# A change to a kernel

A Trainium2 kernel in raw Bass. Each change is traced through the code before it is run; then its result is given, and at the end why.

## The inputs

From the reference program:

~~~python
D_MODEL = 2048
BATCH = 1
SEQ = 256
DEPTH = 1
DEC_BATCH = 8
DEC_SEQ = 1
PAST_LEN = 2048
PAGE_SIZE = 128
S5_WIDTH = D_MODEL // 2
S5_GROUP = 16
S5_GROUPS = S5_WIDTH // S5_GROUP
S5_STATE = 64
HG_WIDTH = D_MODEL // 2
HG_HEAD_DIM = 128
HG_HEADS = HG_WIDTH // HG_HEAD_DIM
HG_CHUNK = 64
SPLIT_SIZES = (S5_WIDTH, HG_WIDTH, HG_WIDTH, HG_WIDTH, HG_WIDTH, D_MODEL, D_MODEL)
IN_COLS = sum(SPLIT_SIZES)
SPLIT_POINTS = tuple(np.cumsum(SPLIT_SIZES)[:-1].tolist())
N_GROUPS = 4
EXPERTS_PER_GROUP = 8
N_EXPERTS = N_GROUPS * EXPERTS_PER_GROUP
TOP_K = 2
D_EXPERT = 256
PLE_DIM = 256
DEEPNORM_ALPHA = (2 * DEPTH) ** 0.25
DEEPNORM_BETA = (8 * DEPTH) ** -0.25
LN_EPS = 1e-5
RMS_EPS = 1e-6
DT_MIN = 1e-3
DT_MAX = 1e-1
kernel_name = "s5_hgrn2_gated_parallel_hiermoe_decoder_step"
F32 = jnp.float32
~~~

The reference program's inputs, by name, type and shape:

~~~text
x_prompt: float32 [1, 256, 2048]
x_sample: float32 [8, 1, 2048]
p_prompt: float32 [1, 1, 256, 256]
p_sample: float32 [1, 8, 1, 256]
state_s5_re: float32 [1, 8, 64, 64]
state_s5_im: float32 [1, 8, 64, 64]
state_hgrn: float32 [1, 8, 8, 128, 128]
w_in: float32 [1, 2048, 9216]
s5_lambda_re: float32 [1, 64, 64]
s5_lambda_im: float32 [1, 64, 64]
s5_log_dt: float32 [1, 64]
s5_b_re: float32 [1, 64, 64, 16]
s5_b_im: float32 [1, 64, 64, 16]
s5_c_re: float32 [1, 64, 16, 64]
s5_c_im: float32 [1, 64, 16, 64]
s5_d: float32 [1, 1024]
s5_w_glu: float32 [1, 1024, 1024]
hg_lower_bounds: float32 [1, 1024]
hg_norm_gain: float32 [1, 128]
w_branch_a: float32 [1, 1024, 2048]
w_branch_b: float32 [1, 1024, 2048]
w_out: float32 [1, 2048, 2048]
ln1_gain: float32 [1, 2048]
ln1_bias: float32 [1, 2048]
w_group_router: float32 [1, 2048, 4]
b_group_router: float32 [1, 4]
w_expert_router: float32 [1, 2048, 32]
b_expert_router: float32 [1, 32]
w_exp_gate: float32 [1, 32, 2048, 256]
w_exp_up: float32 [1, 32, 2048, 256]
w_exp_down: float32 [1, 32, 256, 2048]
w_ple_proj: float32 [1, 256, 2048]
w_ple_gate: float32 [1, 2048, 2048]
ln2_gain: float32 [1, 2048]
ln2_bias: float32 [1, 2048]
~~~

## The kernel

This version passes the check below. Parts that the changes do not touch are left out, as marked.

~~~python
from contextlib import ExitStack
import numpy as np
import concourse.bass as bass
from concourse import mybir
F32 = mybir.dt.float32
F32R = mybir.dt.float32r
I32 = mybir.dt.int32
U32 = mybir.dt.uint32
ALU = mybir.AluOpType
ACT = mybir.ActivationFunctionType
AX_X = mybir.AxisListType.X
P = 128
D = 2048
KD = D // P
T = 256
NB = 8
NT = T + NB
# ... lines 18 to 21 left out
HEADS, HEAD = 8, 128
HG = 4
# ... lines 24 to 29 stand in the diff
PAIRS = [[2 * g, 2 * g + 1] for g in range(NEXP // 2)]
QUADS = [[WIDE + 4 * g + i for i in range(4)] for g in range((NEXP - WIDE) // 4)]
PLANS = [[[0, 1, 2, 3], [4, 5, 6, 7]] + QUADS[:2] + PAIRS[4:6] + QUADS[2:]] + [PAIRS] * 4
BLOCKS = [[[0, 1], [2, 3], [4, 5], [6, 7], [8]]] + [[[2 * b, 2 * b + 1] for b in range(len(PAIRS) // 2)]] * 4
# ... lines 34 to 39 left out
TOK = [(0, 128), (128, 128), (256, 8)]
NORM_ORDER = (2, 0, 1)
# ... lines 42 to 48 stand in the diff
    c[:, C_ID:C_ID + 128] = np.eye(128)
    c[:, C_LT:C_LT + 128] = r[:, None] < r[None, :]
    c[:, C_IO:C_IO + 128] = r[None, :]
    c[:, C_MJ:C_MJ + 4] = (r[:, None] // 32) == np.arange(4)
    c[:, C_MC:C_MC + 2] = ((r[:, None] // 16) % 2) == np.arange(2)
# ... lines 54 to 59 stand in the diff
            (s // (2 * w) == t // (2 * w)) & (s // w % 2 == 0) & (t // w % 2 == 1))
    return c
RD = 4
RH = 2
BLK_IN, BLK_GLU, BLK_BB, BLK_BA, BLK_O, BLK_END = 0, 18, 20, 24, 28, 32
N_IN, N_GLU, N_BB, N_BA, N_O, N_END = 0, 72, 76, 84, 92, 108
# ... lines 66 to 70 left out
def build(nc, t, outs):
# ... lines 72 to 74 left out
    R_XT = R_CONST + 17920
    R_Z = R_XT + KD * NT * 4
    ZSZ = KW * NT * 4
    R_GAB = R_Z + 5 * ZSZ
    R_RAW = R_GAB + 2 * KD * NT * 4
    R_HI = R_RAW + RD * 8192
    R_AR = R_HI + RH * 8192
    assert R_AR + 59776 <= end
    used_const = [R_CONST]
    def at(name, off, shape, dt=F32):
        return nc.alloc_sbuf_tensor_at(name, shape, dt, offset=off)
# ... lines 86 to 93 left out
    ident = const("ident", [P, 128])
# ... lines 95 to 102 left out
    masks = const("masks", [P, 8, 128])
# ... lines 104 to 118 left out
    stats = const("stats", [P, 3, 4, 6])
    mv = const("mv", [P, 3, 2])
    rstd = const("rstd", [P, 3])
    nmr = const("nmr", [P, 3])
    XT = at("XT", R_XT, [P, KD, NT])
    U = at("U", R_Z, [P, KW, NT])
    Q = at("Q", R_Z + ZSZ, [P, KW, NT])
    FG = at("FG", R_Z + 2 * ZSZ, [P, KW, NT])
    IV = at("IV", R_Z + 3 * ZSZ, [P, KW, NT])
    G = at("G", R_Z + 4 * ZSZ, [P, KW, NT])
# ... lines 129 to 138 left out
    BBT = at("BBT", R_AR + 32768, [P, 2, KW, 128])
    CT = at("CT", R_AR + 40960, [P, 2, KW, 128])
# ... lines 141 to 189 left out
    MH = at("MH", R_Z + ZSZ, [P, KD, NT], F32R)
    ML = at("ML", R_Z + 3 * ZSZ, [P, KD, NT], F32R)
# ... lines 192 to 198 left out
    atok = at("atok", R_Z, [P, 3, D])
# ... lines 200 to 205 left out
    SelT = at("SelT", R_AR + 47104, [P, 2, NT], F32R)
    outh = at("outh", R_AR + 16384, [P, 2, 512], F32R)
# ... lines 208 to 214 stand in the diff
    combg = at("combg", masks_at + 3072, [P, 2])
    ln2 = at("ln2", R_Z + 24576, [P, 2, D])
    ln2row = at("ln2row", finT_at, [16, 256])
    rowhi = at("rowhi", xs_at, [16, 256], F32R)
    rowlo = at("rowlo", xs_at + 1024, [16, 256], F32R)
# ... lines 220 to 225 stand in the diff
    wall = at("wall", R_AR + 47264, [P, 2, 36])
    diag = at("diag", sigtmp_at, [P, 2, NT])
# ... lines 228 to 272 left out
    with ExitStack() as ctx:
        def sem(name):
            return ctx.enter_context(nc.semaphore(name))
        bank = [ctx.enter_context(nc.psum_tensor(f"bank{n}", [P, 512], F32)) for n in range(8)]
        s_const, s_id, s_vec = sem("const_loaded"), sem("identity_loaded"), sem("vectors_loaded")
        s_mask = sem("level_masks_loaded")
        s_x = [sem("x_quarter0_loaded"), sem("x_quarter1_loaded"), sem("x_right_loaded")]
        s_par, s_bc = sem("s5_params_loaded"), sem("s5_bc_loaded")
# ... lines 281 to 287 stand in the diff
        sig_ready = sem("sigmoid_ready")
        misc_ready = sem("side_bank_ready")
# ... lines 290 to 310 left out
        h_fin, h_done = sem("hg_final"), sem("hg_done")
# ... lines 312 to 317 stand in the diff
        logT_done, logT_read = sem("logits_summed"), sem("logits_copied")
# ... lines 319 to 327 left out
        m_used = sem("expert_chunk_used")
        silu_done, hid_done, hidT_done = sem("silu_done"), sem("hidden_done"), sem("hidden_transposed")
        out_high, out_low = sem("expert_out_high"), sem("expert_out_low")
        f_var, f_sq, f_out = sem("final_variance"), sem("final_deviation"), sem("final_ready")
        y_out = sem("y_stored")
# ... lines 333 to 375 left out
        misc = {}
# ... lines 377 to 383 left out
        def next_block(rnd, g):
            blk, half, last = block_of(rnd, g)
            return blk + 1 if last and blk + 1 < len(BLOCKS[rnd]) else None
        m_at, m_size = {}, []
# ... lines 388 to 401 left out
        for rnd, plan in enumerate(PLANS):
            for g, experts in enumerate(plan):
                for s in range(4):
                    for i in range(len(experts)):
                        m_at["g", rnd, g, s, i] = len(m_size)
                        m_size.append(32)
                    if rnd == 0 and g in PLE_AT:
                        ple_places(PLE_AT[g], PLE_SLICE.get(s, ()))
# ... lines 410 to 417 stand in the diff
            h = [i for i, (n0, n1) in enumerate(pieces(rnd, g)) if n0 <= nb < n1][0]
            eng.wait_ge(m_used, m_at["d", rnd, g, h, len(PLANS[rnd][g]) - 1] + 1)
# ... lines 420 to 425 left out
        def side_read(eng, name):
            n, b, use = misc[name]
            eng.wait_ge(misc_read[b], use)
        def summed(eng, blk, m):
            if m < 3:
                eng.wait_ge(acc_ready, 3 * blk + m + 1)
                return
            for b0, n0, kqs in ((BLK_O, N_O, 4), (BLK_BA, N_BA, 2), (BLK_BB, N_BB, 2),
                                (BLK_GLU, N_GLU, 2), (BLK_IN, N_IN, 4)):
                if blk >= b0:
                    eng.wait_ge(chunk_used, n0 + kqs * (blk - b0 + 1))
# ... lines 437 to 439 left out
        def _(pe):
            ring = [4, 5, 6, 7]
            def side(name):
                b = ring[0]
                ring.append(ring.pop(0))
                uses[b] += 1
                misc[name] = (len(misc), b, uses[b])
                if uses[b] > 1:
                    pe.wait_ge(misc_read[b], uses[b] - 1)
                return bank[b]
            def stored(name):
                side_read(pe, name)
            def mm(out, w, x, start, stop):
                return nc.tensor.matmul(out, w, x, start=start, stop=stop)
# ... lines 454 to 517 left out
            def hgrn(hg, p):
# ... lines 519 to 538 left out
                if p in range(8):
# ... lines 540 to 543 left out
                    for hp in range(2):
# ... lines 545 to 547 left out
                        for q in range(4):
                            hh, c = 2 * hp + q // 2, q % 2
                            cs = slice(c * 128, (c + 1) * 128)
# ... lines 551 to 692 left out
            def dense(n0, n1, blk0, kqs, xh, xl, after=None, parts=(0, 0)):
                for n in range(n0, n1):
                    kq, blk = (n - n0) % kqs, blk0 + (n - n0) // kqs
# ... lines 696 to 744 left out
            def logits_by_token():
                b = side("log")
                pe.wait_ge(logT_read, 1)
                for tt, (t0, tn) in enumerate(TOK):
                    last = nc.tensor.transpose(b[0:tn, tt * 36:(tt + 1) * 36], logT[:, t0:t0 + tn],
                                               ident[0:36, 0:36])
# ... lines 751 to 757 stand in the diff
                for tt, (t0, tn) in enumerate(TOK):
                    cs = slice(tt * FIXED, (tt + 1) * FIXED)
                    for s in range(tt):
                        mm(b[0:tn, cs], ones[:, 0:tn], memn[:, s, 0:FIXED], s == 0, False)
                    mm(b[0:tn, cs], lowtri[0:tn, 0:tn], memn[0:tn, tt, 0:FIXED], tt == 0, True)
                for tt, (t0, tn) in enumerate(TOK):
                    last = mm(b[:, 3 * FIXED:3 * FIXED + NEXP], ones[0:tn, :], memn[0:tn, tt], tt == 0, tt == 2)
                last.then_inc(misc_ready, 1)
            def counts():
                b = side("rank")
                pe.wait_ge(oh_ready, 3)
                for tt, (t0, tn) in enumerate(TOK):
                    cs = slice(tt * NEXP, (tt + 1) * NEXP)
# ... lines 771 to 778 left out
            def banks_free(m):
                if downs[0]:
                    pe.wait_ge(out_low, 4 * downs[0] - 3 + m)
# ... lines 782 to 785 left out
            def ple_gate(cb, kq):
                c = m_at["pg", cb, kq]
                m_landed(pe, c)
                if cb == 0 and kq == 0:
                    pe.wait_ge(ht_done, KD)
                for m in range(4):
# ... lines 792 to 798 stand in the diff
                last.then_inc(m_used, 1)
            def ple_projection(cb):
                c = m_at["pp", cb]
                m_landed(pe, c)
# ... lines 803 to 809 stand in the diff
                last.then_inc(m_used, 1)
                ples[0] += 1
            def ple_tokens(cb):
                pe.wait_ge(ple_mul, 4 * cb + 4)
                for tt, (t0, tn) in enumerate(TOK):
                    b = side(("ple", cb, tt))
# ... lines 816 to 832 left out
            def slots(rnd, g):
                ne = len(PLANS[rnd][g])
                blk, half, _ = block_of(rnd, g)
# ... lines 836 to 870 left out
            def scatter(rnd, g, nb):
                if nb == 0:
                    stored(("st", rnd, g))
                pe.wait_ge(out_low, 4 * (first_group[rnd] + g) + nb + 1)
                for tt, (t0, tn) in enumerate(TOK):
# ... lines 876 to 881 stand in the diff
                blk, place_in_block, _ = block_of(rnd, g)
                if place_in_block == 0 and (rnd, g) != (0, 0):
                    for u in range(5, 8):
                        stored(("ga", rnd, blk, u))
# ... lines 886 to 889 left out
                for s in range(4):
                    slot = [m_at["g", rnd, g, s, i] for i in range(ne)]
                    if (rnd, g) == (0, 0):
                        for u in FIRST_GATHER[s]:
                            gather(0, 0, u)
                        stored(("ga", 0, 0, 2 * s))
                        stored(("ga", 0, 0, 2 * s + 1))
                    for i in range(ne):
                        m_landed(pe, slot[i])
                    for k in range(4):
                        kx = 4 * s + k
# ... lines 901 to 907 stand in the diff
                                last.then_inc(m_used, 1)
                    between(s)
            def down(rnd, g, after=None):
                ne = len(PLANS[rnd][g])
                width = 128 // ne
                stored(("hid", rnd, g))
                for h, (n0, n1) in enumerate(pieces(rnd, g)):
                    if after is not None and h:
                        for nb in range(*pieces(rnd, g)[h - 1]):
                            after(nb)
                    slot = [m_at["d", rnd, g, h, i] for i in range(ne)]
                    for i in range(ne):
                        m_landed(pe, slot[i])
                    for nb in range(n0, n1):
                        banks_free(nb)
                        for j in range(2):
                            for i in range(ne):
# ... lines 925 to 931 stand in the diff
                    for nb in range(*pieces(rnd, g)[-1]):
                        after(nb)
                downs[0] += 1
# ... lines 935 to 941 left out
            def expert_round(rnd):
                groups = len(PLANS[rnd])
# ... lines 944 to 948 left out
                for g in range(groups):
# ... lines 950 to 973 left out
                    if g:
                        down(rnd, g - 1)
                    if rnd == 0 and g in PLE_AT:
                        ple_tokens(PLE_AT[g])
# ... lines 978 to 984 stand in the diff
                    b = side(("row", again, r))
                    for q in range(2):
                        one = pick[:, 2 * r + q:2 * r + q + 1].to_broadcast([16, 128])
# ... lines 988 to 1000 stand in the diff
            def small_inputs():
                with nc.allow_non_contiguous_dma(reason="three short vectors, a feature on each partition"):
                    sp.dma_start(dskip[:, :], t["s5_d"][0].rearrange("(k p) -> p k", p=P)).then_inc(s_vec, 16)
                    sp.dma_start(lbraw[:, :], t["hg_lower_bounds"][0].rearrange("(k p) -> p k", p=P)).then_inc(
                        s_vec, 16)
                    sp.dma_start(gnorm[:, :], t["hg_norm_gain"][0].rearrange("(k p) -> p k", p=P)).then_inc(s_vec, 16)
                for i, n in enumerate(("s5_b_re", "s5_b_im")):
                    sp.dma_start(braw[:, i], t[n][0].rearrange("(t g) n c -> (g n) t c", g=2)).then_inc(s_bc, 16)
                for i, n in enumerate(("s5_c_re", "s5_c_im")):
                    sp.dma_start(craw[:, i], t[n][0].rearrange("(k g) c n -> (g c) k n", g=8)).then_inc(s_bc, 16)
                for i, n in enumerate(("state_s5_re", "state_s5_im")):
                    sp.dma_start(snat[:, i], t[n][0].rearrange("(r b) (t g) n -> (b t) r (g n)", r=2, g=2)).then_inc(
                        s_bc, 16)
                sp.dma_start(lowtri[:, :], cc[:, C_LT:C_LT + 128]).then_inc(s_const, 16)
                sp.dma_start(iota[:, :], cc[:, C_IO:C_IO + 128]).then_inc(s_const, 16)
                sp.dma_start(small[:, :], cc[:, C_MJ:C_MJ + 16]).then_inc(s_const, 16)
            sp.dma_start(ident[:, :], cc[:, C_ID:C_ID + 128]).then_inc(s_id, 16)
            for i, cs in enumerate((slice(0, D // 4), slice(D // 4, D // 2), slice(D // 2, D))):
                sp.dma_start(xtok[:, 0:2, cs], t["x_prompt"][0][:, cs].rearrange("(t p) d -> p t d", p=P)).then_inc(
                    s_x[i], 32)
                sp.dma_start(xtok[0:NB, 2, cs], t["x_sample"].rearrange("b a d -> (b a) d")[:, cs]).then_inc(
                    s_x[i], 16)
            sp.dma_start(dtn[:, :], t["s5_log_dt"][0].rearrange("(t g) -> t g", g=2)).then_inc(s_par, 16)
            for i, n in enumerate(("s5_lambda_re", "s5_lambda_im")):
                sp.dma_start(parnat[:, i, :], t[n][0].rearrange("(t g) n -> t (g n)", g=2)).then_inc(s_par, 16)
            for n in range(N_END):
                if n == 3:
                    small_inputs()
                if n >= RD:
                    sp.wait_ge(chunk_used, n - RD + 1)
                c = chunk(n)
# ... lines 1032 to 1039 stand in the diff
                    sp.wait_ge(chunk_used, N_END - RD + c - 4 + 1)
                else:
                    sp.wait_ge(chunk_used, N_END - RH + c - 8 + 1)
            def ple_load(cb, kqs):
# ... lines 1044 to 1058 stand in the diff
                def expert(g, i):
                    e = plan[g][i]
                    return bass.ds(e if e < FIXED else number[g][i], 1)
                def gate_up_load(g, s):
                    for i in range(len(plan[g])):
                        c = m_at["g", rnd, g, s, i]
# ... lines 1065 to 1082 stand in the diff
                        number[g] = [sp.value_load(order[0:1, e:e + 1], min_val=0, max_val=NEXP - 1)
                                     for e in plan[g]]
# ... lines 1085 to 1088 left out
                    if g:
                        down_load(g - 1)
# ... lines 1091 to 1102 stand in the diff
            with sp.If(more > 0):
                sp.wait_ge(y_out, 80)
# ... lines 1105 to 1107 left out
                sp.wait_ge(y_out, 160)
            sp.wait_ge(y_out, 80)
        @block.gpsimd
        def _(pool):
            def state_view(x, h):
                return x[0, :, h].rearrange("b k v -> k b v")
            for k in range(KD):
                side_read(pool, ("x", k))
                nc.gpsimd.tensor_tensor(XL[:, k, :], XT[:, k, :], XH[:, k, :].bitcast(F32),
                                        ALU.subtract).then_inc(xt_done, 1)
            pool.wait_ge(trig_done, 3)
            for n, w in enumerate(LEVELS[:-1]):
                cr = Pr[:, :, w - 1:w].to_broadcast([P, NST, w])
                ci = Pi[:, :, w - 1:w].to_broadcast([P, NST, w])
                for i, (dst, x, y, op) in enumerate(((Pr, cr, ci, ALU.subtract), (Pi, ci, cr, ALU.add))):
                    tmp = ptmp[:, :, 0:w]
                    new = dst[:, :, w:2 * w]
                    nc.gpsimd.tensor_tensor(tmp, Pr[:, :, 0:w], x, ALU.mult).then_inc(tab_part, 1)
                    nc.gpsimd.tensor_tensor(new, Pi[:, :, 0:w], y, ALU.mult).then_inc(tab_part, 1)
                    pool.wait_ge(tab_part, 4 * n + 2 * i + 2)
                    nc.gpsimd.tensor_tensor(new, tmp, new, op).then_inc(tab_done, 2)
# ... lines 1129 to 1135 stand in the diff
                               finT[:, ri, :]).then_inc(st_out, 16)
            pool.wait_ge(outT, 2)
            for ri in range(2):
                pool.dma_start(outs[5 + ri][0].rearrange("(r b) (t g) n -> (b t) r (g n)", r=2, g=2),
# ... lines 1140 to 1145 left out
            for h in range(HEADS):
                hg, hh = divmod(h, HG)
                pool.wait_ge(h_new, h + 1)
                pool.dma_start(state_view(outs[7], h), stS[:, h % 2]).then_inc(h_sto[h % 2], 16)
                if h + 2 < HEADS:
                    pool.wait_ge(misc_ready, misc[("os", hg, hh)][0] + 1)
# ... lines 1152 to 1157 left out
            pool.wait_ge(chunk_used, N_BB)
            pool.dma_start(ptok[:, 0:2, :], t["p_prompt"][0, 0].rearrange("(t p) c -> p t c", p=P)).then_inc(
                p_ld, 16)
            pool.dma_start(ptok[0:NB, 2, :], t["p_sample"][0].rearrange("b a c -> (b a) c")).then_inc(p_ld, 32)
            pool.wait_ge(chunk_used, N_BA)
# ... lines 1163 to 1173 left out
            for i, n in enumerate(("ln2_gain", "ln2_bias")):
                pool.dma_start(ln2row[8 * i:8 * i + 8, :], t[n][0].rearrange("(r n) -> r n", r=8)).then_inc(ln2_ld, 16)
            pool.wait_ge(chunk_used, N_END)
            nc.gpsimd.memset(hS[:, :, :].bitcast(F32), 0.0).then_inc(zeroed, 1)
# ... lines 1178 to 1188 stand in the diff
                n, b, use = misc[name]
                act.wait_ge(misc_ready, n + 1)
                return bank[b], misc_read[b]
            for k in range(KD):
                b, read = side(("x", k))
                nc.scalar.activation(XH[:, k, :], b[:, 0:NT], ACT.Copy).then_inc(xh_done, 1)
                if k == 7:
                    act.wait_ge(landed[0], 16)
                    nc.scalar.activation(hi[:, 0, :], raw[:, 0, :], ACT.Copy).then_inc(hi_done, 1)
            act.wait_ge(s_par, 48)
            nc.scalar.activation(dtn[:, :], dtn[:, :], ACT.Exp).then_inc(dt_exp, 1)
            def high(n):
                s = split_count(n)
                act.wait_ge(landed[n % RD], 16 * (n // RD + 1))
                if s >= RH:
                    prev = n - RH if n - RH >= N_GLU or n < N_GLU else 4 * SPLIT_IN - RH + (n - N_GLU)
                    act.wait_ge(chunk_used, prev + 1)
                nc.scalar.activation(hi[:, s % RH, :], raw[:, n % RD, :], ACT.Copy).then_inc(hi_done, 1)
            def hgrn(hg, p):
                what, hh = p if isinstance(p, tuple) else (p, None)
                if p == 0:
                    for c in range(2):
                        b, read = side(("v", hg, c))
                        nc.scalar.activation(vtok[:, c].rearrange("p h v -> p (h v)"), b[:, :],
                                             ACT.Copy).then_inc(read, 1)
                    act.wait_ge(h_zero, 2)
                    for name, dst, quads in (("sv", svq, (0, 64)), ("sk", skq, (0, 32))):
                        b, read = side((name, hg))
                        for r0 in quads:
                            nc.scalar.activation(dst[r0:r0 + NB, :], b[0:NB, :], ACT.Copy).then_inc(h_kvh, 1)
                if p == 8:
                    for c in range(2):
                        b, read = side(("k", hg, c))
                        nc.scalar.activation(ktok[:, c].rearrange("p h v -> p (h v)"), b[:, :],
                                             ACT.Copy).then_inc(read, 1)
# ... lines 1224 to 1244 left out
            for c in range(N_GLU):
# ... lines 1246 to 1258 left out
                if c == 5 or c == 6:
                    for ri in range(2):
                        for half in range(2):
                            b, read = side((c, ri, half))
                            dst = (BBT, CT)[c - 5][:, ri, half * 4:half * 4 + 4, :].rearrange("p k n -> p (k n)")
# ... lines 1264 to 1285 left out
                if c % 4 == 3:
                    for m in range(4):
                        J = blk * 4 + m
                        summed(act, blk, m)
                        src = bank[m][:, 0:NT]
# ... lines 1291 to 1295 left out
                        dst = (U, Q, FG, IV, G)[z][:, j] if z < 5 else (
# ... lines 1297 to 1366 left out
            def ple_sigmoid(cb):
                if cb:
                    act.wait_ge(misc_ready, misc["ple", cb - 1, 2][0] + 1)
                for m in range(4):
                    if m < 3:
                        act.wait_ge(ple_sum, 3 * cb + m + 1)
                    else:
                        act.wait_ge(m_used, m_at["pg", cb, 3] + 1)
                    nc.scalar.activation(plebuf[:, m, :], bank[m][:, 0:NT], ACT.Sigmoid).then_inc(ple_sig, 1)
            def slots(rnd, g):
                b, read = side(("st", rnd, g))
                nc.scalar.activation(SelT[:, g % 2, :], b[:, 0:NT], ACT.Copy).then_inc(read, 1)
# ... lines 1379 to 1385 left out
            def gather(rnd, blk, u):
                b, read = side(("ga", rnd, blk, u))
                n = 128 * len(BLOCKS[rnd][blk])
                for k in range(2 * u, 2 * u + 2):
                    cs = slice(k % 2 * 256, k % 2 * 256 + n)
# ... lines 1391 to 1393 left out
            def store(rnd, g):
                for nb in range(4):
                    down_done(act, rnd, g, nb)
                    if nb >= 2:
                        act.wait_ge(misc_ready, misc["sc", rnd, g, nb - 2, 2][0] + 1)
                    elif first_group[rnd] + g:
                        act.wait_ge(misc_ready, misc[("sc", *group_before(rnd, g), nb + 2, 2)][0] + 1)
# ... lines 1401 to 1406 stand in the diff
            def turn(rnd, g):
                b, read = side(("hid", rnd, g))
                nc.scalar.activation(hidT[:, :, :].rearrange("p j s -> p (j s)"), b[:, 0:256], ACT.Copy).then_inc(
                    read, 1)
# ... lines 1411 to 1417 stand in the diff
                    nxt = next_block(rnd, g)
                    early = 6 if nxt is not None else 0
                    if (rnd, g) == (0, groups - 1):
                        act.wait_ge(ln2_ld, 32)
                        act.wait_ge(misc_ready, misc["ple", 3, 2][0] + 1)
                        nc.scalar.activation(pick[:, :], ident[0:16, 0:16], ACT.Copy)
                        nc.scalar.activation(rowhi[:, :], ln2row[:, :], ACT.Copy).then_inc(row_high, 1)
# ... lines 1425 to 1432 left out
                    if (rnd, g) == (0, groups - 1):
# ... lines 1434 to 1436 left out
                    if rnd == 0 and g in PLE_AT:
# ... lines 1438 to 1444 stand in the diff
                    if r == 0:
                        gate_up_done(act, *((4, len(PLANS[4]) - 1) if again else (0, len(PLANS[0]) - 1)))
                    nc.scalar.activation(ln2[:, r // 4, (r % 4) * 512:(r % 4 + 1) * 512], b[:, :],
                                         ACT.Copy).then_inc(read, 1)
            def final_norm(again):
                act.wait_ge(f_var, again + 1)
                nc.scalar.activation(rstd[:, :], rstd[:, :], ACT.Sqrt).then_inc(f_sq, 1)
# ... lines 1452 to 1462 left out
        def _(dve):
            v = nc.vector
            count = [0]
            told = flagf[:, 1:2]
# ... lines 1467 to 1471 left out
            def side(name):
                n, b, use = misc[name]
                dve.wait_ge(misc_ready, n + 1)
                return bank[b], misc_read[b]
# ... lines 1476 to 1557 left out
            def output_matrix():
# ... lines 1559 to 1561 left out
                for ri in range(2):
                    dst = yblk[:, ri].rearrange("p t c -> p (t c)").rearrange("p (k g n) -> p k g n", g=2, n=64)
# ... lines 1564 to 1566 left out
            def last_powers(i, steps):
# ... lines 1568 to 1572 left out
                dst, x, y, op = ((Pr, cr, ci, ALU.subtract), (Pi, ci, cr, ALU.add))[i]
# ... lines 1574 to 1669 left out
            def level(hg, i):
# ... lines 1671 to 1676 left out
                def half(x, u):
# ... lines 1678 to 2036 left out
            def select(rnd, blk):
                plan = PLANS[rnd]
                groups = BLOCKS[rnd][blk]
# ... lines 2040 to 2200 left out
            def ple_add(cb):
                for tt, (t0, tn) in enumerate(TOK):
                    b, read = side(("ple", cb, tt))
                    cs = slice(cb * 512, (cb + 1) * 512)
# ... lines 2205 to 2220 left out
            def scatter(rnd, g, nb):
                for tt, (t0, tn) in enumerate(TOK):
                    b, read = side(("sc", rnd, g, nb, tt))
                    cs = slice(nb * 512, (nb + 1) * 512)
                    v.tensor_tensor(atok[0:tn, tt, cs], atok[0:tn, tt, cs], b[0:tn, :], ALU.add).then_inc(read, 1)
                if nb == 3:
                    for tt in range(3):
                        side_read(dve, ("sc", rnd, g, nb, tt))
            def store(rnd, g, nb):
                dve.wait_ge(out_high, 4 * (first_group[rnd] + g) + nb + 1)
                v.tensor_tensor(outl[:, nb % 2, :], bank[nb][:, :], outh[:, nb % 2, :].bitcast(F32),
                                ALU.subtract).then_inc(out_low, 1)
# ... lines 2233 to 2251 left out
            def expert_round(rnd):
                groups = len(PLANS[rnd])
                if rnd:
# ... lines 2255 to 2260 left out
                    dve.wait_ge(misc_ready, misc["cg", rnd - 1, len(PLANS[rnd - 1]) - 1][0] + 1)
                    select(rnd, 0)
                    select(rnd, 1)
                for g in range(groups):
                    if (rnd, g) == (0, 1):
                        dve.wait_ge(zeroed, 6)
                    if (rnd, g) == (0, groups - 1):
                        dve.wait_ge(row_high, 1)
                        v.tensor_tensor(rowlo[:, :], ln2row[:, :], rowhi[:, :].bitcast(F32),
                                        ALU.subtract).then_inc(row_low, 1)
# ... lines 2271 to 2282 left out
                if rnd == 0:
                    last_give_back(groups - 1)
                else:
                    give_back(rnd, groups - 1)
            tail = sem("final_chain")
            done = [0]
# ... lines 2289 to 2317 stand in the diff
                    final_link(v.bn_aggr(mv[0:tn, tt, :], stats[0:tn, tt, :, :].rearrange("p a b -> p (a b)")))
                dve.wait_ge(tail, done[0])
                for tt, (t0, tn) in enumerate(TOK):
                    last = v.tensor_scalar(rstd[0:tn, tt:tt + 1], mv[0:tn, tt, 1:2], LN_EPS, None, ALU.add)
                    if tt < 2:
                        final_link(last)
                last.then_inc(f_var, 1)
# ... lines 2325 to 2333 stand in the diff
                            if step == 0:
                                v.scalar_tensor_tensor(out=ynorm[0:tn, tt, cs], in0=atok[0:tn, tt, cs],
# ... lines 2336 to 2345 stand in the diff
            more = dve.value_load(flag[0:1, 0:1], min_val=0, max_val=1)
            with dve.If(more > 0):
                for rnd in range(1, len(PLANS)):
# ... lines 2349 to 2354 stand in the diff
        "s5_w_glu", "hg_lower_bounds", "hg_norm_gain", "w_branch_a", "w_branch_b", "w_out", "ln1_gain",
        "ln1_bias", "w_group_router", "b_group_router", "w_expert_router", "b_expert_router", "w_exp_gate",
        "w_exp_up", "w_exp_down", "w_ple_proj", "w_ple_gate", "ln2_gain", "ln2_bias"]
_OUTS = [(1, T, D), (NB, 1, D), (1, 1, 64, 64), (1, 1, 64, 64), (1, 1, HEADS, 128, 128),
         (1, NB, 64, 64), (1, NB, 64, 64), (1, NB, HEADS, 128, 128)]
def kernel(**inputs):
# ... lines 2361 to 2368 left out
    outs = [nc.dram_tensor(f"out_{i}", shape, F32, kind="ExternalOutput").ap() for i, shape in enumerate(_OUTS)]
# ... lines 2370 to 2372 left out
~~~

## The check

Each version is built for the chip and then run in the instruction-level simulator with its race detector on. The run must end, and the outputs must be finite and agree with the reference within bounds. A version can fail by a data race, a semaphore race, a deadlock, NaN or inf, wrong values, a read of memory that it has not written, or a refusal by the build. The simulator fills memory that was never written with NaN and refuses most reads of bytes that still belong to an earlier tile.

## Change 1, to the kernel above

~~~diff
--- before.py
+++ after.py
@@ -24,6 +24,7 @@
 GROUPS, EPG, FE = 4, 8, 256
 NEXP = GROUPS * EPG
 RM = 10
+EXTRA = 2
 FILLERS = (40, 20)
 FIXED = 8
 WIDE = 12
@@ -42,7 +43,8 @@
 LEVELS = [1, 2, 4, 8, 16, 32, 64]
 C_ID, C_LT, C_IO, C_MJ, C_MC, C_MB, C_MQ = 0, 128, 256, 384, 388, 390, 392
 C_MASK = 400
-C_END = C_MASK + 8 * 128
+C_SEL = C_MASK + 8 * 128
+C_END = C_SEL + 128
 def shape_constants():
     r = np.arange(128)
     c = np.zeros((128, C_END), np.float32)
@@ -54,6 +56,7 @@
     c[:, C_MB:C_MB + 2] = (r[:, None] // 64) == np.arange(2)
     c[:, C_MQ:C_MQ + 8] = (r[:, None] % 32) == np.arange(8)
     c[:, C_MASK:C_MASK + 128] = np.eye(128)
+    c[0:NB, C_SEL:C_SEL + 128] = r[None, :] // 16 == np.arange(NB)[:, None]
     for n, w in enumerate(LEVELS):
         s, t = r[:, None], r[None, :]
         c[:, C_MASK + (n + 1) * 128:C_MASK + (n + 2) * 128] = (
@@ -208,7 +211,8 @@
     outl = at("outl", R_AR + 20480, [P, 2, 512], F32R)
     Xg = at("Xg", R_Z + 24576, [P, KD, 256])
     mslot = [at(f"mslot{n}", off, [P, 2048]) for n, off in enumerate(
-        [R_GAB + 8192 * q for q in range(4)] + [R_RAW + 8192 * q for q in range(4)] + [R_HI, R_HI + 8192])]
+        [R_GAB + 8192 * q for q in range(4)] + [R_RAW + 8192 * q for q in range(4)] + [R_HI, R_HI + 8192] +
+        [R_Z + 8192 * (q + 1) for q in range(EXTRA)])]
     gsil = at("gsil", masks_at, [P, FE])
     hid = at("hid", masks_at + 1024, [P, FE])
     hidT = at("hidT", masks_at + 2048, [P, 2, 128])
@@ -220,6 +224,12 @@
     pick = at("pick", fin_at, [16, 16], F32R)
     ynorm = at("ynorm", R_GAB, [P, 3, D])
     logT = at("logT", R_Z + 40960, [36, NT])
+    srows = at("srows", R_AR + 50272, [P, 128])
+    syn = at("syn", R_AR + 50272 + 512, [P, 128])
+    svecs = at("svecs", R_AR + 50272 + 1024, [P, 2, 128])
+    ssel = at("ssel", R_AR + 49216, [NB, 128])
+    sums2 = at("sums2", R_AR + 49216 + 544, [P, 2])
+    sscal = at("sscal", R_AR + 49216 + 512, [NB, 2])
     wrb = at("wrb", R_AR + 43264, [P, KD, 36])
     lnrow = at("lnrow", R_AR + 45568, [KD, 2, 128])
     wsum = at("wsum", R_AR + 46720, [P, 2, 36])
@@ -281,7 +291,7 @@
         ln_ld, p_ld, r_ld, ln2_ld = sem("ln1_loaded"), sem("p_loaded"), sem("router_loaded"), sem("ln2_loaded")
         row_high, row_low = sem("norm_rows_high"), sem("norm_rows_low")
         landed = [sem(f"chunk_landed{s}") for s in range(RD)]
-        m_land = [sem(f"expert_chunk_landed{n}") for n in range(RM)]
+        m_land = [sem(f"expert_chunk_landed{n}") for n in range(RM + EXTRA)]
         hi_done, lo_done, chunk_used = sem("high_done"), sem("low_done"), sem("chunk_used")
         acc_ready = sem("tile_summed")
         acc_read = [sem(f"bank{m}_read") for m in range(4)]
@@ -312,6 +322,8 @@
         hpre, stat_done = sem("h_pre_ready"), sem("stats_taken")
         ln_var, ln_sq, ln_nmr = sem("variance"), sem("deviation"), sem("ln_scalars")
         gained = sem("gained")
+        f_spread, f_turned, f_small = sem("sample_scalars_ready"), sem("sample_rows_spread"), sem("sample_rows_stored")
+        f_vecs = sem("spread_gain_and_bias_loaded")
         norm_act = sem("normalized")
         w_gained, diag_ready = sem("router_weights_scaled"), sem("diagonals_ready")
         ht_mul, ht_done = sem("features_normalized"), sem("features_ready")
@@ -410,8 +422,10 @@
                 if g:
                     down_places(rnd, g - 1)
             down_places(rnd, len(plan) - 1)
+        def lane(c):
+            return c if c < RM + EXTRA else (c - EXTRA) % RM
         def m_landed(eng, c):
-            eng.wait_ge(m_land[c % RM], sum(m_size[x] for x in range(c % RM, c + 1, RM)))
+            eng.wait_ge(m_land[lane(c)], sum(m_size[x] for x in range(c + 1) if lane(x) == lane(c)))
         def gate_up_done(eng, rnd, g):
             eng.wait_ge(m_used, m_at["g", rnd, g, 3, len(PLANS[rnd][g]) - 1] + 1)
         def down_done(eng, rnd, g, nb):
@@ -751,7 +765,7 @@
                 last.then_inc(misc_ready, 1)
             def keep_clock(n):
                 for i in range(n):
-                    mm(bank[0][:, 0:NT], MH[:, i % 4, 0:128], MH[:, i % 4, :], True, True)
+                    mm(bank[0][:, 0:NT], ML[:, i % 4, 0:128], ML[:, i % 4, :], True, True)
             def fixed_counts():
                 b = side("fixed")
                 pe.wait_ge(oh_ready, 2)
@@ -792,7 +806,7 @@
                     if kq == 0:
                         banks_free(m)
                     for k in range(4):
-                        last = mm(bank[m][:, 0:NT], mslot[c % RM][:, k * 512 + m * 128:k * 512 + (m + 1) * 128],
+                        last = mm(bank[m][:, 0:NT], mslot[lane(c)][:, k * 512 + m * 128:k * 512 + (m + 1) * 128],
                                   HT[:, 4 * kq + k], kq == 0 and k == 0, kq == 3 and k == 3)
                     if kq == 3 and m < 3:
                         last.then_inc(ple_sum, 1)
@@ -803,7 +817,7 @@
                 for m in range(4):
                     pe.wait_ge(ple_sig, 4 * cb + m + 1)
                     for k in range(2):
-                        last = mm(bank[m][:, 0:NT], mslot[c % RM][:, k * 512 + m * 128:k * 512 + (m + 1) * 128],
+                        last = mm(bank[m][:, 0:NT], mslot[lane(c)][:, k * 512 + m * 128:k * 512 + (m + 1) * 128],
                                   pT[:, k], k == 0, k == 1)
                     if m < 3:
                         last.then_inc(ple_prod, 1)
@@ -876,6 +890,20 @@
                     b = side(("sc", rnd, g, nb, tt))
                     mm(b[0:tn, :], SelT[:, g % 2, t0:t0 + tn], outh[:, nb % 2, :], True, False)
                     mm(b[0:tn, :], SelT[:, g % 2, t0:t0 + tn], outl[:, nb % 2, :], False, True).then_inc(misc_ready, 1)
+            def last_scatter(g, nb):
+                cs = slice(nb * 512, (nb + 1) * 512)
+                if nb == 0:
+                    stored(("st", 0, g))
+                banks = []
+                for tt, (t0, tn) in enumerate(TOK):
+                    banks.append(side(("sc", 0, g, nb, tt)))
+                    stored(("sc", 0, g - 1, nb, tt))
+                    mm(banks[tt][0:tn, :], ident[0:tn, 0:tn], atok[0:tn, tt, cs], True, False)
+                pe.wait_ge(out_low, 4 * g + nb + 1)
+                for tt, (t0, tn) in enumerate(TOK):
+                    mm(banks[tt][0:tn, :], SelT[:, g % 2, t0:t0 + tn], outh[:, nb % 2, :], False, False)
+                    mm(banks[tt][0:tn, :], SelT[:, g % 2, t0:t0 + tn], outl[:, nb % 2, :], False,
+                       True).then_inc(misc_ready, 1)
             def gate_up(rnd, g, between):
                 ne = len(PLANS[rnd][g])
                 width = 128 // ne
@@ -901,7 +929,7 @@
                         for i in range(ne):
                             rows = slice(width * i, width * (i + 1))
                             x = place_in_block * 128 + width * i
-                            w = mslot[slot[i] % RM].rearrange("p (i k f) -> p k i f", k=4, i=2)
+                            w = mslot[lane(slot[i])].rearrange("p (i k f) -> p k i f", k=4, i=2)
                             last = mm(bank[4][rows, :].rearrange("p (i f) -> p i f", i=2),
                                       Xg[:, kx, x:x + width], w[:, k], kx == 0, kx == 15)
                             if k == 3:
@@ -925,7 +953,7 @@
                                 rows = slice(width * i, width * (i + 1))
                                 at_ = (j * (n1 - n0) + nb - n0) * 512
                                 last = mm(bank[nb][rows, :], hidT[:, j, rows],
-                                          mslot[slot[i] % RM][:, at_:at_ + 512], j == 0, j == 1)
+                                          mslot[lane(slot[i])][:, at_:at_ + 512], j == 0, j == 1)
                                 if nb == n1 - 1 and j == 1:
                                     last.then_inc(m_used, 1)
                 if after is not None:
@@ -978,7 +1006,10 @@
                     turn(rnd, g)
                 for nb in range(4):
                     scatter(rnd, groups - 2, nb)
-                down(rnd, groups - 1, lambda nb: scatter(rnd, groups - 1, nb))
+                if rnd:
+                    down(rnd, groups - 1, lambda nb: scatter(rnd, groups - 1, nb))
+                else:
+                    down(rnd, groups - 1, lambda nb: last_scatter(groups - 1, nb))
             def norm_rows(again):
                 pe.wait_ge(row_low, 1)
                 for r in range(8):
@@ -988,13 +1019,19 @@
                         mm(b[:, q * 256:(q + 1) * 256], one, rowhi[:, :], True, False)
                         last = mm(b[:, q * 256:(q + 1) * 256], one, rowlo[:, :], False, True)
                     last.then_inc(misc_ready, 1)
+            def spread_sample_scalars(again):
+                b = side(("samples", again))
+                pe.wait_ge(f_spread, again + 1)
+                mm(b[:, 0:2], ssel[:, :], sscal[:, :], True, True).then_inc(misc_ready, 1)
             expert_round(0)
+            spread_sample_scalars(0)
             pe.wait_ge(flag_ready, 1)
             more = pe.value_load(flag[0:1, 0:1], min_val=0, max_val=1)
             with pe.If(more > 0):
                 for rnd in range(1, len(PLANS)):
                     expert_round(rnd)
                 norm_rows(1)
+                spread_sample_scalars(1)
         @block.sync
         def _(sp):
             cc = t["consts"]
@@ -1032,8 +1069,12 @@
                 sp.dma_start(raw[:, n % RD, :].rearrange("p (k n) -> p k n", k=c.shape[1]), c).then_inc(
                     landed[n % RD], 16)
             def slot_free(c):
-                if c >= RM:
+                if c >= 2 * RM + EXTRA:
                     sp.wait_ge(m_used, c - RM + 1)
+                elif c >= RM + EXTRA:
+                    sp.wait_ge(m_used, c - RM - EXTRA + 1)
+                elif c >= RM:
+                    sp.wait_ge(chunk_used, N_END)
                 elif c < 4:
                     sp.wait_ge(a_lo, 9)
                 elif c < 8:
@@ -1044,15 +1085,15 @@
                 for kq in kqs:
                     c = m_at["pg", cb, kq]
                     slot_free(c)
-                    sp.dma_start(mslot[c % RM].rearrange("p (k n) -> p k n", k=4),
+                    sp.dma_start(mslot[lane(c)].rearrange("p (k n) -> p k n", k=4),
                                  t["w_ple_gate"][0].rearrange("(k p) n -> p k n", p=P)[
-                                     :, 4 * kq:4 * kq + 4, cb * 512:(cb + 1) * 512]).then_inc(m_land[c % RM], 16)
+                                     :, 4 * kq:4 * kq + 4, cb * 512:(cb + 1) * 512]).then_inc(m_land[lane(c)], 16)
                 if 3 in kqs:
                     c = m_at["pp", cb]
                     slot_free(c)
-                    sp.dma_start(mslot[c % RM][:, 0:1024].rearrange("p (k n) -> p k n", k=2),
+                    sp.dma_start(mslot[lane(c)][:, 0:1024].rearrange("p (k n) -> p k n", k=2),
                                  t["w_ple_proj"][0].rearrange("(k p) n -> p k n", p=P)[
-                                     :, :, cb * 512:(cb + 1) * 512]).then_inc(m_land[c % RM], 16)
+                                     :, :, cb * 512:(cb + 1) * 512]).then_inc(m_land[lane(c)], 16)
             def expert_round(rnd):
                 plan = PLANS[rnd]
                 number = {}
@@ -1065,18 +1106,18 @@
                         slot_free(c)
                         for half, name in enumerate(("w_exp_gate", "w_exp_up")):
                             src = t[name][0, expert(g, i)].rearrange("o (p k) f -> p (o k) f", p=P)
-                            dst = mslot[c % RM][:, 1024 * half:1024 * (half + 1)]
+                            dst = mslot[lane(c)][:, 1024 * half:1024 * (half + 1)]
                             sp.dma_start(dst.rearrange("p (k f) -> p k f", k=4),
-                                         src[:, 4 * s:4 * s + 4, :]).then_inc(m_land[c % RM], 16)
+                                         src[:, 4 * s:4 * s + 4, :]).then_inc(m_land[lane(c)], 16)
                 def down_load(g):
                     for h, (n0, n1) in enumerate(pieces(rnd, g)):
                         for i in range(len(plan[g])):
                             c = m_at["d", rnd, g, h, i]
                             slot_free(c)
                             src = t["w_exp_down"][0, expert(g, i)].rearrange("o (j p) d -> p (o j) d", p=P)
-                            dst = mslot[c % RM][:, 0:1024 * (n1 - n0)]
+                            dst = mslot[lane(c)][:, 0:1024 * (n1 - n0)]
                             sp.dma_start(dst.rearrange("p (j d) -> p j d", j=2),
-                                         src[:, :, 512 * n0:512 * n1]).then_inc(m_land[c % RM], 16)
+                                         src[:, :, 512 * n0:512 * n1]).then_inc(m_land[lane(c)], 16)
                 for g in range(len(plan)):
                     if plan[g][0] >= FIXED:
                         sp.wait_ge(order_ready, 1)
@@ -1091,12 +1132,16 @@
                 down_load(len(plan) - 1)
             expert_round(0)
             def store_rows(again):
-                for tt, (t0, tn) in enumerate(TOK):
-                    dst = outs[0][0, t0:t0 + tn, :] if tt < 2 else outs[1].rearrange("b a d -> (b a) d")
-                    for half in range(2 if tt < 2 else 1):
-                        cs = slice(1024 * half, 1024 * (half + 1)) if tt < 2 else slice(0, D)
-                        sp.wait_ge(f_out, 6 * again + (2 * tt + half + 1 if tt < 2 else 6))
+                sp.wait_ge(f_turned, again + 1)
+                sp.dma_start(srows[:, :], atok[0:NB, 2, :]).then_inc(f_small, 16)
+                for tt, (t0, tn) in enumerate(TOK[0:2]):
+                    dst = outs[0][0, t0:t0 + tn, :]
+                    for half in range(2):
+                        cs = slice(1024 * half, 1024 * (half + 1))
+                        sp.wait_ge(f_out, 5 * again + 2 * tt + half + 1)
                         sp.dma_start(dst[:, cs], ynorm[0:tn, tt, cs]).then_inc(y_out, 16)
+                sp.wait_ge(f_out, 5 * again + 5)
+                sp.dma_start(outs[1].rearrange("b a (c j) -> (b a c) j", c=16), syn[:, :]).then_inc(y_out, 16)
             store_rows(0)
             sp.wait_ge(flag_ready, 1)
             more = sp.value_load(flag[0:1, 0:1], min_val=0, max_val=1)
@@ -1129,7 +1174,7 @@
                     pool.wait_ge(tab_done, 4 * n + 2 * i + 2)
             pool.wait_ge(xt_used, NST)
             pool.wait_ge(outT, 1)
-            pool.dma_start(masks[:, :, :], t["consts"][:, C_MASK:C_END].rearrange("p (h n) -> p h n", h=8)).then_inc(
+            pool.dma_start(masks[:, :, :], t["consts"][:, C_MASK:C_SEL].rearrange("p (h n) -> p h n", h=8)).then_inc(
                 s_mask, 16)
             for ri in range(2):
                 pool.dma_start(outs[2 + ri].rearrange("a b (t g) n -> (a b t) (g n)", g=2),
@@ -1178,11 +1223,18 @@
             for buf in range(2):
                 nc.gpsimd.memset(sels[:, buf, :].bitcast(F32), 0.0).then_inc(zeroed, 1)
             pool.wait_ge(flag_ready, 1)
+            pool.wait_ge(m_used, RM + EXTRA)
             for tt in range(3):
                 nc.gpsimd.memset(atok[:, tt, :], 0.0).then_inc(zeroed, 1)
             pool.wait_ge(st_out, 16 * 6)
             for i in range(2):
                 pool.wait_ge(h_sto[i], 16 * 4)
+            pool.wait_ge(misc_ready, misc["ple", 3, 2][0] + 1)
+            pool.dma_start(ssel[:, :], t["consts"][0:NB, C_SEL:C_SEL + 128]).then_inc(f_vecs, 16)
+            for i, n in enumerate(("ln2_gain", "ln2_bias")):
+                for b in range(NB):
+                    pool.dma_start(svecs[16 * b:16 * b + 16, i, :], t[n][0].rearrange("(c j) -> c j", c=16)).then_inc(
+                        f_vecs, 16)
         @block.scalar
         def _(act):
             def side(name):
@@ -1401,6 +1453,20 @@
                     else:
                         act.wait_ge(sel_ready, 2)
                     nc.scalar.activation(outh[:, nb % 2, :], bank[nb][:, :], ACT.Copy).then_inc(out_high, 1)
+            def copy_sums(g, nb):
+                for tt, (t0, tn) in enumerate(TOK):
+                    b, read = side(("sc", 0, g, nb, tt))
+                    nc.scalar.activation(atok[0:tn, tt, nb * 512:(nb + 1) * 512], b[0:tn, :],
+                                         ACT.Copy).then_inc(read, 1)
+            def last_store(g):
+                for nb in range(4):
+                    down_done(act, 0, g, nb)
+                    if nb < 2:
+                        act.wait_ge(misc_ready, misc["sc", 0, g - 1, nb + 2, 2][0] + 1)
+                    nc.scalar.activation(outh[:, nb % 2, :], bank[nb][:, :], ACT.Copy).then_inc(out_high, 1)
+                    if nb:
+                        for done in ((0, 1) if nb == 1 else (nb,)):
+                            copy_sums(g, done)
             def silu(rnd, g):
                 gate_up_done(act, rnd, g)
                 nc.scalar.activation(gsil[:, :], bank[4][:, 0:FE], ACT.Silu).then_inc(silu_done, 1)
@@ -1411,7 +1477,7 @@
             def expert_round(rnd):
                 groups = len(PLANS[rnd])
                 if rnd == 1:
-                    act.wait_ge(f_out, 6)
+                    act.wait_ge(f_out, 5)
                 for u in range(8):
                     gather(rnd, 0, u)
                 for g in range(groups):
@@ -1438,7 +1504,10 @@
                         ple_sigmoid(PLE_AT[g])
                     turn(rnd, g)
                 store(rnd, groups - 2)
-                store(rnd, groups - 1)
+                if rnd:
+                    store(rnd, groups - 1)
+                else:
+                    last_store(groups - 1)
             def norm_rows(again):
                 for r in range(8):
                     b, read = side(("row", again, r))
@@ -2289,29 +2358,23 @@
             def final_link(ins):
                 done[0] += 1
                 ins.then_inc(tail, 1)
+            def last_statistics(g, nb):
+                for tt, (t0, tn) in enumerate(TOK):
+                    side_read(dve, ("sc", 0, g, nb, tt))
+                    final_link(v.bn_stats(stats[0:tn, tt, nb, :], atok[0:tn, tt, nb * 512:(nb + 1) * 512]))
             def row_statistics(nb):
                 for tt, (t0, tn) in enumerate(TOK):
                     final_link(v.bn_stats(stats[0:tn, tt, nb, :], atok[0:tn, tt, nb * 512:(nb + 1) * 512]))
             def last_give_back(g):
                 store(0, g, 0)
                 store(0, g, 1)
-                scatter(0, g, 0)
-                scatter(0, g, 1)
-                side_read(dve, ("sc", 0, g, 0, 2))
-                side_read(dve, ("sc", 0, g, 0, 1))
-                side_read(dve, ("sc", 0, g, 0, 0))
-                row_statistics(0)
+                last_statistics(g, 0)
+                last_statistics(g, 1)
                 store(0, g, 2)
-                for tt in range(3):
-                    side_read(dve, ("sc", 0, g, 1, tt))
-                row_statistics(1)
-                scatter(0, g, 2)
+                last_statistics(g, 2)
                 store(0, g, 3)
-                for tt in range(3):
-                    side_read(dve, ("sc", 0, g, 2, tt))
-                row_statistics(2)
-                scatter(0, g, 3)
-                row_statistics(3)
+                last_statistics(g, 3)
+                v.memset(told, 0.0).then_inc(f_turned, 1)
             def final_norm(again):
                 dve.wait_ge(tail, done[0])
                 for tt, (t0, tn) in enumerate(TOK):
@@ -2325,9 +2388,11 @@
                 dve.wait_ge(f_sq, again + 1)
                 final_link(v.reciprocal(rstd[:, :], rstd[:, :]))
                 dve.wait_ge(tail, done[0])
+                final_link(v.tensor_copy(sscal[:, 0:1], mv[0:NB, 2, 0:1]))
+                v.tensor_copy(sscal[:, 1:2], rstd[0:NB, 2:3]).then_inc(f_spread, 1)
                 for r in range(5, 8):
                     side_read(dve, ("row", again, r))
-                for tt, (t0, tn) in enumerate(TOK):
+                for tt, (t0, tn) in enumerate(TOK[0:2]):
                     for step in range(2):
                         for half in range(2):
                             cs = slice(1024 * half, 1024 * (half + 1))
@@ -2336,10 +2401,20 @@
                                                        scalar=mv[0:tn, tt, 0:1], in1=ln2[0:tn, 0, cs],
                                                        op0=ALU.subtract, op1=ALU.mult).then_inc(gained, 1)
                             else:
-                                dve.wait_ge(gained, 6 * again + 2 * tt + half + 1)
+                                dve.wait_ge(gained, 5 * again + 2 * tt + half + 1)
                                 v.scalar_tensor_tensor(out=ynorm[0:tn, tt, cs], in0=ynorm[0:tn, tt, cs],
                                                        scalar=rstd[0:tn, tt:tt + 1], in1=ln2[0:tn, 1, cs],
                                                        op0=ALU.mult, op1=ALU.add).then_inc(f_out, 1)
+                b, read = side(("samples", again))
+                v.tensor_copy(sums2[:, :], b[:, 0:2]).then_inc(read, 1)
+                dve.wait_ge(f_small, 16 * again + 16)
+                dve.wait_ge(f_vecs, 16 * 17)
+                side_read(dve, ("samples", again))
+                v.scalar_tensor_tensor(out=syn[:, :], in0=srows[:, :], scalar=sums2[:, 0:1], in1=svecs[:, 0, :],
+                                       op0=ALU.subtract, op1=ALU.mult).then_inc(gained, 1)
+                dve.wait_ge(gained, 5 * again + 5)
+                v.scalar_tensor_tensor(out=syn[:, :], in0=syn[:, :], scalar=sums2[:, 1:2], in1=svecs[:, 1, :],
+                                       op0=ALU.mult, op1=ALU.add).then_inc(f_out, 1)
             expert_round(0)
             final_norm(0)
             dve.wait_ge(flag_ready, 1)
@@ -2349,6 +2424,8 @@
                     expert_round(rnd)
                 for nb in range(4):
                     row_statistics(nb)
+                dve.wait_ge(tail, done[0])
+                v.memset(told, 0.0).then_inc(f_turned, 1)
                 final_norm(1)
 _INS = ["x_prompt", "x_sample", "p_prompt", "p_sample", "state_s5_re", "state_s5_im", "state_hgrn", "w_in",
         "s5_lambda_re", "s5_lambda_im", "s5_log_dt", "s5_b_re", "s5_b_im", "s5_c_re", "s5_c_im", "s5_d",
~~~

### Trace

1. Hunks in order.
   - `EXTRA = 2`. A constant block `C_SEL` of 128 columns is added, and `C_END` moves.
   - `c[0:NB, C_SEL:...]` is filled with a row selector.
   - `mslot` gains two slots at R_Z+8192 and R_Z+16384.
   - New buffers: `srows`, `syn`, `svecs`, `ssel`, `sums2`, `sscal` in the R_AR area.
   - `m_land` gets 12 entries. New semaphores: `f_spread`, `f_turned`, `f_small`, `f_vecs`.
   - `lane(c)` replaces `c % RM` in every load, wait and matmul.
   - `keep_clock` reads ML instead of MH.
   - PE gets `last_scatter` and `spread_sample_scalars`.
   - SP gets a new `slot_free` and `store_rows`. The mask load ends at `C_SEL`.
   - Pool waits `m_used` 12 before zeroing atok, then loads ssel and svecs.
   - ACT gets `copy_sums` and `last_store`, and waits f_out 5.
   - DVE gets `last_statistics`, and the sample rows are handled apart with counts of 5.

2. Constants. C_SEL = 400+1024 = 1424 and C_END = 1552. The level masks end at C_MASK+8*128 = 1424, so they do not touch the selector. `r[None, :] // 16 == np.arange(NB)[:, None]` is [8,128]. The mask DMA takes C_MASK:C_SEL, 1024 columns as h=8 by 128, which closes.

3. Slots. ZSZ = 8*264*4 = 8448. Slots 10 and 11 cover R_Z+8192 to R_Z+24576, ending where Xg begins. They lie over atok tt=1 and tt=2 and over MH (R_Z+8448 to 25344).
   - Lanes: c=0..11 give 0..11, c=12 gives 0, c=21 gives 9, c=22 gives 0.
   - `slot_free`: c=12 waits m_used 1 (chunk 0, lane 0). c=21 waits 10 (chunk 9). c=22 waits 13 (chunk 12, lane 0). c=10 and 11 wait `chunk_used, N_END`.
   - `m_landed` sums the sizes over the same lane, so every lane agrees.

4. Does anything still use MH when chunk 10 lands? The last dense block is over at chunk_used 108. `keep_clock` was the later reader and now reads ML rows 0..3, R_Z+25344 to 29568. Do writes of Xg (R_Z+24576 on) race with those reads? Xg is copied out of gather banks after misc_ready. Those increments sit on matmuls later on PE, and the Trainium skill's TensorE page says matmuls complete in program order. Any call in the left-out lines before the first gather is therefore covered. Other buffers over R_Z in the left-out lines cannot be seen.

5. Does the zeroing of atok race with slots 10 and 11? `pool.wait_ge(m_used, RM + EXTRA)` is 12, so chunks 0..11 are used. Group (0,0) alone has 16 gate/up chunks, so 12 is reached inside its gate_up. That needs no atok. The `zeroed` total is 1+2+3 = 6, and DVE waits for 6 only at (0,1). sels and hS are zeroed before the new wait. No cycle appears.

6. last_scatter, nb=0. Three `side` calls take three ring banks before any misc_ready. The ring starts with four; even if bank 4 were set aside, three distinct ones remain.
   - `stored(("sc", 0, g - 1, nb, tt))` orders the atok read after the DVE addition.
   - Each bank has start=True once, on its ident matmul, then two accumulating matmuls. Groups are open in different banks, so no has_written bits are cleared.
   - F32 with F32 and F32R with F32R are paired, and the contraction sizes tn and 128 match.

7. Waits around it.
   - ACT, nb=0: outh[0]. nb=1: outh[1], then copy_sums(0) and copy_sums(1). nb=2: outh[0], copy_sums(2). nb=3: outh[1], copy_sums(3).
   - PE nb=1 needs the reads of nb=0, given by copy_sums(0), which needs down_done for bank 1. Whether that is in the first piece or the second, PE gets there before last_scatter(1).
   - outh[0] is rewritten at nb=2 after copy_sums(0) waited misc_ready for all three tt, so the PE reads are over. The DVE read of outh[0] came before out_low, which PE waited for.
   - outh[1] at nb=3 is covered by copy_sums(1) likewise. DVE `store(0, g, 2)` writes outl[0] after out_high of nb=2, also after those reads.
   - DVE order is store 0, store 1, statistics 0, 1, store 2, statistics 2, store 3, statistics 3. Each statistics step waits for an ACT copy that needs only earlier stores. No cycle.

8. Is ACT's atok write ordered? It follows the misc_ready of the matmul that followed PE's ident read. bn_stats follows `side_read`, which is met by ACT's copy. misc_read[b] is incremented by one engine per use, and PE opens the next use only after it, so no wait has two candidates.

9. Final counts.
   - f_out: 2+2+1 = 5. `gained`: 2, 4, 5, with waits at 2*tt+half+1 and 5.
   - y_out: four halves plus one = 80, again 160.
   - f_vecs: 1+16 DMAs = 272 = 16*17. f_small: 16*again+16.
   - ACT in round 1 waits f_out 5, after every DVE read of ln2.

10. sscal. The first copy signals `tail`, the second signals f_spread, and PE waits only for f_spread. VectorE is a strict FIFO, and its next instruction begins after the pipe has emptied. rstd was waited for through `tail`. The matmul [8,128] by [8,2] gives [128,2] with value b on partitions 16b..16b+15. sums2 is read after `side_read`.

11. Samples. `f_turned` sits on a memset of told after statistics 3, which waited for all of ACT's copies, so the SP read of atok is ordered. In round two `tail` is waited for first. srows is rewritten only after the DVE reads, since `gained` was waited for. syn is rewritten only after y_out 80, through SP's later loads and f_small. Sample b, piece c lands on partition 16b+c, which matches svecs, ssel and the output view "(b a c) j".

12. Is `sp.dma_start(srows[:, :], atok[0:NB, 2, :])` accepted, with [128,128] from [8,2048]? Both have 16384 elements and each side takes its partitions from dim 0 alone. The Trainium skill does not state that both sides need one shape; its DMA page picks the engine count from each pattern's own slowest dim. This stays a risk at the builder.

13. Space. SelT ends at R_AR+47104+2112 = 49216, exactly where ssel starts. sscal is at 49728 to 49736, sums2 at 49760 to 49768, and svecs ends at 52320, below 59776. The earlier owners there are in left-out lines. The Pool wait on misc ("ple", 3, 2) covers PLE buffers, whose last PE reader is that matmul or an earlier one. Round reuse of these bytes cannot be read here.

14. Weighing. The slot, lane, bank and semaphore counts all agree. The riskiest access is the load of chunks 10 and 11 over atok and MH, closed by `chunk_used, N_END`, the ML switch and `m_used, RM + EXTRA`. What remains is the reshaping DMA and unseen aliases. The forecast is a pass.

Verdict before the run: it passes the check (chance of passing: 77 in 100).

### Result

The version failed with a data race.

~~~text
RaceCondition: Single-core race (core 0)
READ(ssel_176) without proper synchronization with prior op WRITE(ssel_176) that updates spread_gain_and_bias_loaded to 16, but this READ only waited on spread_gain_and_bias_loaded >= 0. The prior op is SDMA packets on SWDGE queue 0 (qPoolDynamic) engines 0,1,2,3,4,5,6,7 (#35 on engine 0).
Prior Instruction I-25463 :  PL DMACopy wait:S[side_bank_ready]>=283 out=[dt.float32@ssel_176_set:[[128, 8], [1, 128]]] in=[dt.float32@in_consts_set+1424:[[1552, 8], [1, 128]]] queue=qPoolDynamic mode=Copy oob_is_err=True cce_op=AluOpType.bypass single_packet=False ant_dge_precooked=False  update:S[spread_gain_and_bias_loaded]+=16
Current Instruction I-8395 :  PE Matmult wait:S[sample_scalars_ready]>=1 out=[dt.float32@bank5_set:[[512, 128], [1, 2]]] in=[dt.float32@sscal_178_set:[[2, 8], [1, 2]], dt.float32@ssel_176_set:[[128, 8], [1, 128]]] start_tensor_calc=True stop_tensor_calc=True tile_size=(32, 128) tile_position=(0, 0)  update:S[side_bank_ready]++1
~~~

## Trying a fix

The message sets a Pool DMA writing `ssel`, which raises `spread_gain_and_bias_loaded` to 16, against a PE matmul reading `ssel` with 0 waited on that semaphore. The PE's printed wait is `sample_scalars_ready` >= 1; 283 on `side_bank_ready` belongs to the Pool. Apart from the bank wait in `side`, the change's `spread_sample_scalars` waits only for `f_spread`, raised by DVE after writing `sscal`. DVE waits for `f_vecs` only after that matmul, so nothing orders the load before it. PE must wait itself, with the full count: one `ssel` load plus 2 * 8 `svecs` loads, 17 DMAs, 272. A wait for 16 would not do, since their engine increments can mix. The wait belongs beside the read; DVE's later wait already covers `svecs`, and `srows` has `f_small`.

~~~diff
--- before.py
+++ after.py
@@ -1023,4 +1023,5 @@
                 b = side(("samples", again))
                 pe.wait_ge(f_spread, again + 1)
+                pe.wait_ge(f_vecs, 16 * 17)
                 mm(b[:, 0:2], ssel[:, :], sscal[:, :], True, True).then_inc(misc_ready, 1)
             expert_round(0)
~~~

At 272 every `f_vecs` DMA has landed, so the `ssel` write precedes the matmul. The Pool loads wait on earlier work, including the last PLE matmul, and need nothing from `spread_sample_scalars`, so no cycle appears. Round two finds 272 already reached. No count or space changes. The remaining risk is a fault hidden behind this stop: the reshaping stores, `sums2`, `syn`, or reuse of these bytes in left-out lines. A pass is likely. Chance of passing: 85 in 100.

The patched version passed the check.

The run confirms the missing wait; the patched version was not run on a chip. The patch cures the fault and keeps the change whole. The matmul now also waits for the 16 `svecs` loads, which it does not read. A separate semaphore for `ssel` would be narrower. Moving DVE's `f_vecs` wait ahead of the copy that raises `f_spread` would also order the read, so the sentence above that PE must wait itself is too strict. Neither alternative was run.

## Why change 1 failed

The deciding rule is in the Trainium skill's DMA page: only the full completion count shows that data has landed. Before the change neither `ssel` nor its load existed, so no earlier wait could protect the read. Nothing orders the pair on a chip either. A load that lands after the read would give wrong means and deviations for the sample rows (not run).

The trace in hindsight. Step 10 went wrong. It wrote "PE waits only for f_spread" and closed on `sscal` alone. The matmul has two SBUF operands, and the step never asked who writes `ssel`. Step 9 counted `f_vecs` correctly but did not ask which engine waits for it, or when. Step 13 placed `ssel` in memory and used Pool's wait only to protect earlier owners of the bytes; step 14 then ranked other accesses as riskiest.

Step 10 also overstated a rule: it took the emptied pipe as cover for the first `sscal` copy. A VectorE instruction that is not held starts before the pipe has emptied, and DRAIN is not a data-visibility fence. The message does not object to that pair, and the patched version keeps it and passes. The reshaping DMA doubted in step 12 also stays in the patched version.

To carry over. When a change adds an instruction fed by a new DMA, list every operand and find, on the reading engine before that read, a wait that implies the DMA's full count; a wait on another engine that itself follows the read does not protect that read.
